# A change to a kernel

A Trainium2 kernel in Tile. Each change is traced through the code before it is run; then its result is given, and at the end why.

## The inputs

From the reference program:

~~~python
D_MODEL = 1024
BATCH = 1
SEQ = 1024
DEPTH = 1
HEAD_DIM = 64
RWKV_WIDTH = D_MODEL // 2
RWKV_HEADS = RWKV_WIDTH // HEAD_DIM
DECAY_LORA = 64
ICLR_LORA = 64
RWKV_GN_EPS = 64e-5
NSA_WIDTH = D_MODEL // 4
NSA_HEADS = NSA_WIDTH // HEAD_DIM
N_BRANCH = 3
CMP_BLOCK = 32
CMP_STRIDE = 16
SEL_BLOCK = 64
SEL_TOPK = 16
WINDOW = 512
MEM_LEN = 256
MEM_WIDTH = D_MODEL // 4
MEM_HEADS = 4
MEM_HEAD_DIM = MEM_WIDTH // MEM_HEADS
MIX_WIDTH = RWKV_WIDTH + NSA_WIDTH + MEM_WIDTH
ROPE_THETA = 500000.0
ROPE_DIM = HEAD_DIM // 4
Q_BLOCK = 128
NORM_EPS = 1e-6
NEG_INF = -1e30
FORCE_SCORE = 1e4
RWKV_SIZES = (RWKV_WIDTH, RWKV_WIDTH, RWKV_WIDTH, RWKV_WIDTH, DECAY_LORA, ICLR_LORA)
NSA_SIZES = (NSA_WIDTH, NSA_WIDTH, NSA_HEADS * N_BRANCH) + (HEAD_DIM,) * 6
MEM_SIZES = (MEM_WIDTH, MEM_WIDTH)
RWKV_COLS = sum(RWKV_SIZES)
NSA_COLS = sum(NSA_SIZES)
MEM_COLS = sum(MEM_SIZES)
IN_COLS = RWKV_COLS + NSA_COLS + MEM_COLS
RET_WIDTH = D_MODEL // 2
RET_HEADS = 4
CONV_GROUPS = 8
def setup_inputs(seed=0):
    out = dict(first_inputs(seed))
    for name, value in second_inputs(seed + 1).items():
        if name != "x":
            out[name + "_2"] = value
    return out
def setup_inputs(seed=0):
    import zlib
    import numpy as np
    out = dict(_drawn_inputs(seed))
    spreads = {}
    factors = {'rwkv_w_up': 8.0,
     'rwkv_ln_b': 4.623,
     'nsa_gate_b': 3.035,
     'ret_gn_w_2': 4.198,
     'norm2_w_2': 2.793,
     'router_g_b_2': 5.733,
     'router_e_b_2': 7.725,
     'final_norm_w_2': 2.856}
    for name, (base, spread) in spreads.items():
        noise = np.random.default_rng([zlib.crc32(name.encode()), seed]).standard_normal(out[name].shape)
        drawn = base * np.exp(spread * noise) if base else spread * noise
        out[name] = jnp.asarray(drawn.astype(out[name].dtype))
    for name, factor in factors.items():
        out[name] = (out[name] * factor).astype(out[name].dtype)
    return out
~~~

## The kernel

This version passes the check below. Parts that the changes do not touch are left out, as marked.

~~~python
import math
from contextlib import ExitStack
import numpy as np
import concourse.bass as bass
import concourse.tile as tile
from concourse import mybir
F32 = mybir.dt.float32
F32R = mybir.dt.float32r
BF = mybir.dt.bfloat16
I32 = mybir.dt.int32
U32 = mybir.dt.uint32
AF = mybir.ActivationFunctionType
OP = mybir.AluOpType
AX = mybir.AxisListType
PSUM = bass.MemoryType.PSUM
T, D, P = 1024, 1024, 128
NT = T // P
KD = D // P
EPS = 1e-6
GN_EPS = 64e-5
NEG = -1e30
CS = 64
NCH = T // CS
HS = 4
NE = 64
CAP = 64
NOV = 32
NCOL = P
NOSLOT = 4096
DR = D + 16
GAMMA = [1.0 - 2.0 ** (-5.0 - h) for h in range(HS)]
def _rope(theta, half, n):
    inv = np.float32(theta) ** (-np.arange(half, dtype=np.float32) / np.float32(half))
    ang = np.arange(n, dtype=np.float32)[:, None] * inv.astype(np.float32)[None, :]
    return np.cos(ang).astype(np.float32), np.sin(ang).astype(np.float32)
# ... lines 36 to 78 left out
_GROUPS = (("causal", "edge", "causalT", "edgeT", "before", "ones"), ("ncos", "nsin", "tcos", "tsin", "tcaus", "gam"),
           ("iota", "slotv"))
_C = _constants()
_late = [k for g in _GROUPS for k in g]
_C = {**{k: v for k, v in _C.items() if k not in _late}, **{k: _C[k] for k in _late}}
_COFF = {}
# ... lines 85 to 88 left out
_GOFF = [_COFF[g[0]][0] for g in _GROUPS] + [_n]
CST = np.ascontiguousarray(np.concatenate(list(_C.values()), 1).astype(np.float32))
def body(tc, a, out, stop=None, dbg=None):
# ... lines 92 to 95 left out
    def pool(name, bufs, space=None, stack=None, **kw):
        if space is not None:
            kw["space"] = space
        if space is not bass.MemoryType.DRAM:
            kw["reuse_waits"] = "tile"
        return (stack or top).enter_context(tc.tile_pool(name=name, bufs=bufs, **kw))
# ... lines 102 to 104 left out
    def banks(stack, name, **tags):
        cur["pool"], cur["tags"] = pool(name, 1, PSUM, stack), tags
    def ps_tile(tag, name):
        n, b = cur["tags"][tag]
        return cur["pool"].tile([P, 512 * n], F32, tag=tag, bufs=b, name=name)
    def PS2(name):
        return ps_tile("p2", name)
    def P1(name):
        return ps_tile("p1", name)
    def Q1(name):
        return ps_tile("q1", name)
# ... lines 116 to 121 left out
    at = pool("at", 1, stack=s2, side="right")
    x0 = rw.tile([P, 3, D], F32, tag="E", name="x0")
    x0 = [x0[:, i] for i in range(3)] + [rw.tile([P, D], F32, tag="GT", name="x3")]
    cst = const.tile([P, _GOFF[0]], F32, name="cst")
# ... lines 126 to 128 left out
    def K(name):
        o, n = _COFF[name]
        return cst[:, o:o + n]
    def late(name):
        o, n = _COFF[name]
        return a["cst"][:, o:o + n]
    ident = K("ident")
    i64 = K("i64")
    maskb = const.tile([P, _GOFF[1] - _GOFF[0]], BF, name="maskb")
    causb, edgeb, causTb, edgeTb, beforeb, onesb = [maskb[:, x * P:(x + 1) * P] for x in range(6)]
    mhalf = const.tile([P, 64], F32, name="mhalf")
    nc.vector.memset(mhalf, -0.5)
    warm = const.tile([P, 1], F32, name="warm")
    nc.scalar.activation(warm, mhalf[:, 0:1], AF.Tanh)
    vec = const.tile([P, 224], F32, name="vec")
    nvec = [0]
    def vcol(n):
        nvec[0] += n
        return vec[:, nvec[0] - n:nvec[0]]
    def cols(src, n, eng=None):
        t = vcol(n)
        (eng or nc.gpsimd).dma_start(t, bass.AP(tensor=src.tensor, offset=src.offset, ap=[[1, P], [P, n]]),
                                     allow_slow_non_contiguous=True)
        return t
    def rsqrt(out_, in_, mul, add, tmp=None):
        n = 1
        for d in in_.shape[1:]:
            n *= d
        nc.vector.tensor_scalar(out_, in_, mul, add, op0=OP.mult, op1=OP.add)
        e = mhalf[0:in_.shape[0], :n]
        if len(in_.shape) > 2:
            e = e.rearrange("p (a b) -> p a b", a=in_.shape[1])
        nc.gpsimd.tensor_tensor(out_, out_, e, op=OP.pow)
    H2 = T // 2
    TH = NT // 2
    lohi = (slice(0, 64), slice(64, 128))
    ring = {"J": ["pj"], "V": ["v"]}
    turn = {"J": 0, "V": 0}
    def ring_tile(kind, name):
        turn[kind] += 1
        return ps_tile(ring[kind][turn[kind] % len(ring[kind])], name)
    def J1(name):
        return ring_tile("J", name)
    def V1(name):
        return ring_tile("V", name)
    def R1(name):
        return ps_tile("r", name)
    def S1(name):
        return ps_tile("s", name)
    def O1(name):
        return ps_tile("o", name)
    def load_w(src, parts, k0=0, kk=KD):
# ... lines 181 to 183 left out
        for h in range(2):
            hi, lo = [wp.tile([P, KD * P // 2], F32R, tag="w" + m, name="w" + m, bufs=4)[:, :g * n]
                      .rearrange("p (k n) -> p k n", k=g) for m in ("hi", "lo")]
            raw = wp.tile([P, KD * P // 2], F32, tag="wraw", name="wraw", bufs=4)[:, :g * n].rearrange("p (k n) -> p k n", k=g)
# ... lines 188 to 196 left out
    def row_rs(wk, xt, **kw):
        ss = wk.tile([P, 1], F32, tag="nss", name="nss", bufs=2)
        junk = wk.tile([P, D], BF, **{**dict(tag="junk", name="junk", bufs=1), **kw})
        nc.scalar.activation(junk, xt, AF.Square, accum_out=ss)
        rs = wk.tile([P, 1], F32, tag="nrs", name="nrs", bufs=2)
        rsqrt(rs, ss, 1.0 / D, EPS)
        return rs
    def row_gain(wk, name, src, bufs=1):
        t = wk.tile([P, D], F32, name=name, bufs=bufs)
        nc.sync.dma_start(t, bass.AP(tensor=src.tensor, offset=src.offset, ap=[[0, P], [1, D]]))
        return t
    def to_T(rows, hi, lo, gcol, t0=0):
        n = len(rows) * P
        t = slice(t0, t0 + n)
        for k in range(KD):
            pt = J1("ptr")
            for i, r in enumerate(rows):
                nc.tensor.transpose(pt[:, i * P:(i + 1) * P], r[:, k * P:(k + 1) * P], ident)
            nc.scalar.activation(hi[:, k, t], pt[:, 0:n], AF.Copy, scale=gcol[:, k:k + 1])
            nc.vector.scalar_tensor_tensor(lo[:, k, t], pt[:, 0:n], gcol[:, k:k + 1], hi[:, k, t].bitcast(F32),
                                           op0=OP.mult, op1=OP.subtract)
    first = []
    def proj(src, parts, hT=None):
        hT = hT or hTs
        n = sum(w for _, w in parts)
        ps = J1("pcm")
        for k, (wh, wl) in enumerate(first.pop() if first else load_w(src, parts)):
            for j, (w, h) in enumerate(((wh, hT[0]), (wh, hT[1]), (wl, hT[0]))):
                nc.tensor.matmul(ps[0:n], w, h[:, k], start=(k == 0 and j == 0), stop=(k == KD - 1 and j == 2))
        return ps[0:n]
# ... lines 227 to 232 left out
    def h_tiles(n=H2):
        return [hp.tile([P, KD, n], F32R, tag=f"h{m}", name=f"hT{m}") for m in "hl"]
    gcin = cols(a["norm_in_g"], KD, nc.scalar)
    memk = res.tile([P, 2, 256], F32, name="memk")
    memv = res.tile([P, 2, 256], F32, name="memv")
    def norm_row(xt):
        nc.vector.tensor_scalar(xt, xt, row_rs(wk1, xt, tag="put", bufs=3), None, op0=OP.mult)
    def norm_in(src, n, gcol, hi, lo):
        for i in range(0, n, 2):
            rows = []
            for j in range(i, i + 2):
                xt = wk1.tile([P, D], F32, tag="xr", name="xr", bufs=2)
                nc.sync.dma_start(xt, src[j * P:(j + 1) * P, :])
                norm_row(xt)
                rows.append(xt)
            to_T(rows, hi, lo, gcol, i * P)
            yield 4
# ... lines 250 to 258 left out
    identb = const.tile([P, P], BF, name="identb")
    nc.vector.tensor_copy(identb, ident)
    mu = cols(a["rwkv_mu"], 17, nc.sync)
    omu = const.tile([P, 17], F32, name="omu")
# ... lines 263 to 271 left out
    hka = const.tile([P, 4], F32, name="hka")
    oka = const.tile([P, 4], F32, name="oka")
    PCa = const.tile([P, 4, NCH], F32, name="PCa")
    edge = const.tile([P, 17], F32, name="edge")
    d_AR = dram.tile([NCH, P, 4, 2, CS], F32, name="d_AR")
    d_BK = dram.tile([NT, P, 4, 2, P], F32, name="d_BK")
    d_VA = dram.tile([NCH, 2, CS, 2, 4, CS], F32, name="d_VA")
    d_gb = dram.tile([NT, P, 2, 4, P], F32, name="d_gb")
    d_y = dram.tile([KD, P, T], F32, name="d_y")
    ch = lambda z: z.rearrange("p (c t) -> p c t", t=CS)
    by_tile = lambda z: z.rearrange("p (n t) -> p n t", t=P)
    def tmp1(name, n=H2, bufs=1, tag=None):
        return wk1.tile([P, n], F32, tag=tag or name, name=name, bufs=bufs)
    def put():
        return tmp1("put", bufs=3)
    def mixed(H, c0, j, t):
        ps = proj(w_in, [(c0, P)])
        m = mu[:, j:j + 1]
        nc.scalar.activation(t, ps, AF.Copy, scale=omu[:, j:j + 1])
        nc.vector.scalar_tensor_tensor(t[:, 1:], ps[:, 0:H2 - 1], m, t[:, 1:], op0=OP.mult, op1=OP.add)
        if H:
            nc.vector.scalar_tensor_tensor(t[:, 0:1], edge[:, j:j + 1], m, t[:, 0:1], op0=OP.mult, op1=OP.add)
        else:
            nc.vector.tensor_copy(edge[:, j:j + 1], ps[:, H2 - 1:H2])
        return t
    def by_token(H, p, x, src):
        pt = V1("pvt")
        for i in range(TH):
            nc.tensor.transpose(pt[:, i * P:(i + 1) * P], src[:, i * P:(i + 1) * P], ident)
        s = put()
        nc.scalar.activation(s, pt, AF.Copy)
        for c in range(2):
            for h in range(2):
                nc.sync.dma_start(d_VA[8 * H + c:8 * H + 8:2, h, :, x, p].rearrange("n t v -> t n v"),
                                  s[lohi[c]].rearrange("t (n h v) -> t n h v", n=TH, h=2)[:, :, h])
    def derive(H, p, lora, tw, rest):
        ts = slice(TH * H, TH * H + TH)
        pc_ = slice(p * P, (p + 1) * P)
        tiles = [slice(i * P, (i + 1) * P) for i in range(TH)]
        up = wk1.tile([P, 2, P], F32, tag="up", name="lup", bufs=2)
# ... lines 312 to 326 left out
        Pw = wk1.tile([P, 8, CS + 1], F32, tag="Pw", name="Pw")
# ... lines 328 to 343 left out
        ri = wk1.tile([P, 8], F32, tag="ri", name="ri")
# ... lines 345 to 383 left out
        def bonus():
            pbn = V1("pbn")
            nc.tensor.matmul(pbn, K("hsum"), r, start=True, stop=True)
            o = put()
            nc.vector.tensor_tensor(o, pbn, v, op=OP.mult)
            nc.sync.dma_start(d_gb[ts, :, 1, p].rearrange("n q t -> q n t"), by_tile(o))
        rest.append(bonus)
    def rwkv_proj(H):
        lora = mixed(H, 2048, 16, tmp1("lora"))
        tw = wk1.tile([65, H2], F32, tag="tw", name="tw")
        nc.vector.memset(tw[64:65], 1.0)
        nc.scalar.activation(tw[0:64], lora[0:64], AF.Tanh)
        yield 5
        rest = []
        for p in range(4):
            yield from derive(H, p, lora, tw, rest)
        rest.pop()()
    N0 = 2176
    M0 = N0 + 908
    ksT = res.tile([P, T], F32R, name="ksT")
    kwT = res.tile([P, T], F32R, name="kwT")
    vsw = res.tile([P, NT, 2, P], F32R, name="vsw")
    gl = res.tile([P, NT, 12], F32, name="gl")
    kcv = res.tile([P, 16 + H2], F32, name="kcv")
    cact = res.tile([P, 64], F32, name="cact")
    kcT, vcm = [[res.tile([P, 64], F32, name=f"{n}{H}") for H in range(2)] for n in ("kcT", "vcm")]
# ... lines 410 to 419 left out
    d_q = dram.tile([NT, P, 4, P], F32, name="d_q")
    d_qn = dram.tile([NT, P, 2, P], F32, name="d_qn")
    d_mq = dram.tile([NT, P, 2, P], F32, name="d_mq")
    d_gate = dram.tile([NT, P, 4, P], F32, name="d_gate")
    def compress(H):
# ... lines 425 to 434 left out
        for g in range(4):
            cw1 = wp.tile([P, KD * P // 2], F32, tag="wraw", name="cw1", bufs=4).rearrange("p (j o) -> p j o", j=8)
# ... lines 437 to 444 left out
        cth = wk1.tile([P, 32], F32, tag="cth", name="cth")
# ... lines 446 to 448 left out
        cw2 = wk1.tile([P, 2, 64], F32, tag="cw2", name="cw2")
# ... lines 450 to 464 left out
    def att_proj(H):
# ... lines 466 to 471 left out
        rope = wk1.tile([P, 2, H2], F32, tag="xr", name="rope", bufs=2)
        for x, n in enumerate(("ncos", "nsin")):
            nc.sync.dma_start(rope[:, x], late(n)[:, cs])
        def turned(src, eng):
            xs, xc = put(), tmp1("xc", tag="kn")
            eng.tensor_tensor(xs, src, rope[:, 1], op=OP.mult)
            eng.tensor_tensor(xc, src, rope[:, 0], op=OP.mult)
            yield 6
            pd = V1("pd")
            nc.tensor.matmul(pd, K("rot"), xs, start=True, stop=True)
            nc.vector.tensor_tensor(xc, pd, xc, op=OP.add)
            return xc
# ... lines 484 to 553 left out
    d_n = dram.tile([2, 4, 8, 4, 32, 32], F32, name="d_n")
    d_t = dram.tile([2, 2, 4, 8, 4, 32, 32], F32, name="d_t")
    AR = rw.tile([P, 2, 4, 3, CS], F32, name="AR")
    TT = rw.tile([P, 2, 4, CS], F32, name="TT")
# ... lines 558 to 560 left out
    def rtile(tag, shape, bufs=1, name=None):
        return rw.tile([P] + shape, F32, tag=tag, name=name or tag, bufs=bufs)
    def inverse(H):
        ts = slice(TH * H, TH * H + TH)
        for p in range(4):
            AB = rtile("BK", [2, H2], name="AB")
# ... lines 567 to 574 left out
            N = rtile("UV", [8, CS], name="N")
# ... lines 576 to 598 left out
    def rwkv_tile(i):
        H, c0 = i // TH, 2 * (i % TH)
        PC = [(p, c) for c in range(2) for p in range(4)]
# ... lines 602 to 604 left out
        BK = rtile("BK", [4, 2, P])
        nc.sync.dma_start(BK, d_BK[i])
        UV = rtile("UV", [2, 2, 4, CS])
# ... lines 608 to 620 left out
        E = rtile("E", [4, 2, 2, 192])
# ... lines 622 to 660 left out
        GT = rtile("GT", [8, P])
        for g in range(2):
# ... lines 663 to 668 left out
            W = rtile("W", [4, 64])
# ... lines 670 to 682 left out
        py = R1("pY")
# ... lines 684 to 705 left out
        Y = rtile("Y", [4 * P])
# ... lines 707 to 740 left out
    one16 = const.tile([16, P], F32R, name="one16")
    nc.vector.tensor_scalar(one16, ident[0:16], 0.0, 1.0, op0=OP.mult, op1=OP.add)
    def finish_heads(i, o, x):
        sqh = at.tile([P, 4, 64], F32, tag="sqh", name="sqh")
        nc.vector.tensor_tensor(sqh, o, o, op=OP.mult)
        st = at.tile([P, 4], F32, tag="st", name="st", bufs=2)
        nc.vector.tensor_reduce(st, sqh, axis=AX.X, op=OP.add)
        rsqrt(st, st, 4.0 / 64, 4 * EPS)
        sg = at.tile([P, 2, P], F32, tag="sg", name="sg", bufs=2)
# ... lines 750 to 760 left out
    def mem_tile(i):
        mq = at.tile([P, 2, P], F32, tag="qn", name="mq")
        nc.sync.dma_start(mq, d_mq[i])
        nm = at.tile([P, 4], F32, tag="nm", name="nm", bufs=2)
        dn = at.tile([P, 4], F32, tag="dn", name="dn", bufs=2)
        prs = []
        for e in range(2):
# ... lines 768 to 772 left out
            pr = at.tile([P, 2, 256], F32, tag="acc", name="prm", bufs=3)
# ... lines 774 to 779 left out
        for e in range(2):
# ... lines 781 to 784 left out
            pT = at.tile([P, 4, P], F32R, tag="pl", name="pTm", bufs=2).bitcast(F32)
# ... lines 786 to 794 left out
        o = at.tile([P, 4, 64], F32, tag="o", name="om", bufs=2)
# ... lines 796 to 799 left out
    def nsa_tile(i):
        H = i // TH
        qd = at.tile([P, 4 * P], F32, tag="acc", name="qd", bufs=3)
        nc.sync.dma_start(qd, d_q[i].rearrange("q h t -> q (h t)"))
        qn = at.tile([P, 2, P], F32, tag="qn", name="qn")
        nc.sync.dma_start(qn, d_qn[i])
        qh = at.tile([P, 4 * P], F32R, tag="qh", name="qh")
        nc.scalar.activation(qh, qd, AF.Copy)
        ql = at.tile([P, 4 * P], F32R, tag="ql", name="ql")
        nc.vector.tensor_sub(ql, qd, qh.bitcast(F32))
        den = at.tile([P, 4, 3], F32, tag="den", name="den", bufs=2)
        b0 = max(0, i - 4)
        sc = at.tile([P, 4, 64], F32, tag="sc", name="sc")
# ... lines 813 to 819 left out
        mc = at.tile([P, 4], F32, tag="mc", name="mc")
# ... lines 821 to 829 left out
        pcT = at.tile([P, 2, P], F32, tag="sqh", name="pcT")
        nc.scalar.activation(pcT, pt[:, 0:256].rearrange("p (c t) -> p c t", c=2), AF.Copy)
        yield 0.5
        o = at.tile([P, 4, 64], F32, tag="o", name="on", bufs=2)
# ... lines 834 to 838 left out
        def weight(br, d):
            nc.vector.tensor_scalar(den[:, :, br], d, 1e-30, None, op0=OP.max)
            nc.vector.reciprocal(den[:, :, br], den[:, :, br])
            nc.vector.tensor_tensor(den[:, :, br], den[:, :, br], gl[:, i].rearrange("p (h b) -> p h b", b=3)[:, :, br],
                                    op=OP.mult)
            return den[:, :, br:br + 1].to_broadcast([P, 4, 64])
        nc.vector.tensor_tensor(o, o, weight(0, den[:, :, 0]), op=OP.mult)
        yield 0.5
        mx = at.tile([P, 2, 4, 2], F32, tag="mx", name="mx")
        sm = at.tile([P, 2, 4, 2], F32, tag="sm", name="sm")
        for br, kT in enumerate((ksT, kwT)):
# ... lines 850 to 869 left out
            if len(cut) > 2:
                m, mb = at.tile([P, 4], F32, tag="mc", name="m"), mx[:, br]
                nc.vector.tensor_tensor(m, mb[:, :, 0], mb[:, :, 1], op=OP.min)
                nc.vector.tensor_tensor(mb, m[:, :, None].to_broadcast([P, 4, 2]), mb, op=OP.subtract)
                nc.scalar.activation(mb, mb, AF.Exp)
                nc.vector.tensor_tensor(sm[:, br], sm[:, br], mb, op=OP.mult)
                nc.vector.tensor_tensor(sm[:, br, :, 0], sm[:, br, :, 0], sm[:, br, :, 1], op=OP.add)
                nc.vector.tensor_copy(mb[:, :, 0], m)
        mm = at.tile([P, 2, 8], F32R, tag="mm", name="mm")
# ... lines 879 to 885 left out
        nms = at.tile([16, P], F32, tag="qn", name="nms")
        nc.vector.tensor_copy(nms, pt[0:16, 0:P])
        yield 0.204
        for br, kT in enumerate((ksT, kwT)):
            s0 = b0 if br else 0
            nmb = at.tile([16, 4, P], F32R, tag="nmb", name="nmb")
            nc.vector.tensor_tensor(nmb, nms[:, None, :].to_broadcast([16, 4, P]),
                                    nsel[:, br, :, None].to_broadcast([16, 4, P]), op=OP.mult)
            po = O1("poT")
            def with_v(b, ph, pl):
                for p_ in (ph, pl):
                    nc.tensor.matmul(po, vsw[:, b, br], p_, start=(b == s0 and p_ is ph), stop=(b == i and p_ is pl))
            ready = None
            for b in range(s0, i + 1):
                ps = S1("pS")
                blk = kT[:, b * P:(b + 1) * P]
                mask = causTb if b == i else edgeTb if br == 1 and b == i - 4 else None
                nc.tensor.matmul(ps, blk, qh, start=True, stop=False)
                nc.tensor.matmul(ps, blk, ql, start=False, stop=False)
# ... lines 905 to 908 left out
                ph = at.tile([P, 4 * P], F32R, tag="ph", name="ph", bufs=2)
                nc.scalar.activation(ph, ps, AF.Exp)
                pl, pf = at.tile([P, 4 * P], F32R, tag="pl", name="pl", bufs=2), at.tile([P, 4 * P], F32, tag="acc", name="pf", bufs=3)
# ... lines 912 to 921 left out
            oS = at.tile([P, 4 * P], F32R, tag="pl", name="oS", bufs=2).bitcast(F32)
# ... lines 923 to 929 left out
            t = at.tile([P, 4, 64], F32, tag="sqh", name="ob")
# ... lines 931 to 934 left out
    def recur(H):
        yield from inverse(H)
        for i in range(TH * H, TH * H + TH):
            yield from rwkv_tile(i)
        yield from ends.pop()
    def attend(H):
        for i in range(TH * H, TH * H + TH):
            yield from mem_tile(i)
            yield from nsa_tile(i)
    d_x1 = dram.tile([NT, P, D], F32, name="d_x1")
    d_y2 = dram.tile([KD, P, T], F32, name="d_y2")
    d_x2 = dram.tile([T, DR], F32, name="d_x2")
    w_in2 = a["w_in_2"][0]
    keep = const
    Sst = keep.tile([P, HS, P], F32, name="Sst")
    hist = keep.tile([P, 4, 2], F32, name="hist")
    rcon = keep.tile([P, _GOFF[3] - _GOFF[2]], F32, name="rcon")
    nc.gpsimd.dma_start(rcon, a["cst"][:, _GOFF[2]:_GOFF[3]])
    rc = {k: rcon[:, _COFF[k][0] - _GOFF[2]:_COFF[k][0] - _GOFF[2] + _COFF[k][1]] for k in _GROUPS[2]}
    ex = keep.tile([P, NT, 2], F32, name="ex")
    rank = keep.tile([P, NT, 2], F32, name="rank")
    cnt = [keep.tile([P, NE], F32, name=f"cnt{H}") for H in range(2)]
    idx0 = keep.tile([P, NE // 2], F32, name="idx0")
    idx2 = keep.tile([P, NE // 2], I32, name="idx2")
    idxt = keep.tile([P, NE // 2], I32, name="idxt")
    ovr2 = keep.tile([CAP, NOV], I32, name="ovr2")
    ovrt = keep.tile([CAP, NOV], I32, name="ovrt")
    eov = keep.tile([1, NOV + 1], I32, name="eov")
# ... lines 963 to 974 left out
    def out_proj(wk, H, wsrc, ysrc, rsrc, order, then=None):
        cs = slice(H2 * H, H2 * H + H2)
        rows = [wk.tile([P, D], F32, tag="rr", name="rr", bufs=4) for _ in range(TH)]
        def parts(g):
            ys = []
            for k in range(2):
                yh, yl = [wk.tile([P, H2], F32R, tag=f"y{m}", name=f"y{m}", bufs=4) for m in "hl"]
                yr = wp.tile([P, H2], F32, tag="wraw", name="yr", bufs=4)
                nc.sync.dma_start(yr, ysrc[2 * g + k, :, cs])
                nc.scalar.activation(yh, yr, AF.Copy)
                nc.vector.tensor_sub(yl, yr, yh.bitcast(F32))
                ys.append((yh, yl))
            return ys
# ... lines 988 to 1013 left out
    def close_first(H, wk, wg=None):
        gf = row_gain(wg or wk, "g", a["norm_final_g"])
        rows = yield from out_proj(wk, H, a["w_out"][0], d_y, lambda i: a["x"][0, i * P:(i + 1) * P, :], (2, 3, 0, 1))
        for i, rr in enumerate(rows):
            n = TH * H + i
            nc.vector.scalar_tensor_tensor(rr, rr, row_rs(wk, rr), gf, op0=OP.mult, op1=OP.mult)
            nc.sync.dma_start(d_x1[n], rr)
            if "x1" in dbg:
                nc.sync.dma_start(dbg["x1"][n * P:(n + 1) * P], rr)
            nc.scalar.activation(rr, rr, AF.Copy, scale=row_rs(wk, rr))
        return rows
    proj_ = proj
    def turn_rows(rows):
        h2 = h_tiles()
        to_T(rows, *h2, gc1)
        return h2
    def second_mixer(H, h2):
        proj = lambda src, parts: proj_(src, parts, h2)
        ts, cs = slice(TH * H, TH * H + TH), slice(H2 * H, H2 * H + H2)
        with ExitStack() as st:
            wk = pool("wkE", 1, stack=st)
            def tmp(name, bufs=1, tag=None):
                return wk.tile([P, H2], F32, tag=tag or name, name=name, bufs=bufs)
            rope = wk.tile([P, 2, H2], F32, name="rope2")
# ... lines 1038 to 1040 left out
            tcaus = wk.tile([P, P], F32, name="tcaus")
            nc.sync.dma_start(tcaus, late("tcaus"))
            def turned(h, x, gam):
                ps = proj(w_in2, [(512 * x + h * P, P)])
                xs, xc = tmp("xs", 2), tmp(f"qk{x}", 2)
                nc.vector.tensor_tensor(xc, ps, rope[:, 0], op=OP.mult)
                for o, r in zip(lohi, lohi[::-1]):
                    nc.vector.tensor_tensor(xs[o], ps[r], rope[r, 1], op=OP.mult)
                nc.gpsimd.tensor_tensor(xc, xs, xc, op=OP.add)
                nc.gpsimd.tensor_tensor(by_tile(xc), by_tile(xc), gam[:, x, None, :].to_broadcast([P, TH, P]),
                                        op=OP.mult)
                return xc
            def by_token(src, name):
                pt = V1("pbt")
                for n in range(TH):
                    nc.tensor.transpose(pt[:, n * P:(n + 1) * P], src[:, n * P:(n + 1) * P], ident)
                t = tmp(name, 2)
                nc.scalar.activation(t, pt, AF.Copy)
                return t
            def retention(h):
                gam = wk.tile([P, 2, P], F32, tag="gam", name="gam", bufs=2)
                nc.sync.dma_start(gam, gamd[:, :, h])
                qT = turned(h, 0, gam)
                yield 6
                kT = turned(h, 1, gam)
                yield 6
                v = tmp("xs", 2)
# ... lines 1068 to 1077 left out
            def drive(g):
                behind = rest.pop() if rest else iter(())
                for c in g:
                    yield c
                    yield next(behind, 0)
                for c in behind:
                    yield c
            def retain(h, qT, kT, kt, vt, sg):
# ... lines 1086 to 1097 left out
                for n, t in enumerate(tl):
# ... lines 1099 to 1101 left out
                    if (H, n) == (1, TH - 1):
                        break
                    dst = St[:, tl[n + 1]] if n + 1 < TH else Sst[:, h]
                    if first:
                        nc.vector.tensor_scalar(dst, pv[:, t], g128, None, op0=OP.mult)
                    else:
                        nc.vector.tensor_tensor(dst, pv[:, t], St[:, t], op=OP.add)
                        nc.vector.tensor_scalar(dst, dst, g128, None, op0=OP.mult)
# ... lines 1110 to 1116 left out
                bs = wk.tile([P, TH, 6], F32, tag="bs", name="bs", bufs=2)
                mv = wk.tile([P, TH, 2], F32, tag="mv", name="mv", bufs=2)
# ... lines 1119 to 1121 left out
                rs = wk.tile([P, TH], F32, tag="rs", name="rs", bufs=2)
                rsqrt(rs, mv[:, :, 1], 4.0, 4 * EPS)
                rt = tmp("sT", 1)
                for n, t in enumerate(tl):
                    nc.vector.tensor_scalar(rt[:, t], po[:, t], mv[:, n, 0:1], rs[:, n:n + 1], op0=OP.subtract,
                                            op1=OP.mult)
                yield 2
# ... lines 1129 to 1134 left out
            def conv(c):
                u, acc = tmp("cu", 2, "xs"), tmp("ca", 2, "kt")
                cu = wk.tile([P, H2 + 2], F32, tag="cc", name="cc")
                nc.scalar.activation(u, proj(w_in2, [(3072 + c * P, P)]), AF.Copy)
                yield 5
                if H:
                    nc.vector.tensor_copy(cu[:, 0:2], hist[:, c])
                else:
                    nc.vector.memset(cu[:, 0:2], 0.0)
                nc.vector.tensor_tensor(cu[:, 2:], proj(w_in2, [(2560 + c * P, P)]), u, op=OP.mult)
# ... lines 1145 to 1157 left out
    def router(wk, H):
        ts = slice(TH * H, TH * H + TH)
        n8, n2, n1, m64 = [P, TH, 8], [P, TH, 2], [P, TH], [P, 2, 2, NE]
        def tmp(shape, name, dt=F32):
            return wkR.tile(shape, dt, name=name)
        L, rs = tmp([P, TH, 72], "L"), tmp(n1, "rs4")
        m8, ix, oh, es, m8e, ixe = [tmp(n8, n, U32 if n[0] == "i" else F32) for n in ("m8", "ix", "oh", "es", "m8e", "ixe")]
        gs = tmp(n1, "gs")
        Ms = tmp([P, TH, NE], "Msb", BF)
        work = wkR.tile([P, D], F32, tag="g", name="work")
        Mall = work[:, 0:512].rearrange("p (t c e) -> p t c e", t=TH, c=2)
        O = work[:, 512:768].rearrange("p (t c e) -> p t c e", t=2, c=2)
        rk = work[:, 768:1024].rearrange("p (t c e) -> p t c e", t=2, c=2)
        sel, earlier = tmp([P, 2, 8, 8], "sel"), tmp([P, 2, NE], "earlier")
        Vall = tmp([P, TH, 2, NE], "Vall")
        pi = O1("pidx")
        gl8 = L[:, :, 0:8]
        def tile_(i, rr, c):
# ... lines 1176 to 1178 left out
            tT = wk.tile([P, 4, P], F32, tag="tT", name="tT", bufs=2)
            for k in range(4):
                nc.scalar.activation(tT[:, k], pt[:, k * P:(k + 1) * P], AF.Copy, scale=gc2[:, 4 * c + k:4 * c + k + 1])
            if c:
                junk = wk.tile([P, D], BF, tag="junk", name="junk")
# ... lines 1184 to 1213 left out
            M, V = Mall[:, q], Vall[:, q]
# ... lines 1215 to 1233 left out
            nc.vector.tensor_reduce(rank[:, n], rk, axis=AX.X, op=OP.add)
            nc.vector.tensor_tensor(O, iota[:, None, None, 0:CAP].to_broadcast(m64), rank[:, n, :, None].to_broadcast(m64),
                                    op=OP.is_equal)
            if i == TH - 1:
                if H:
                    nc.vector.tensor_tensor(cnt[1], pk[:, 2 * NE:3 * NE], cnt[0], op=OP.add)
                else:
                    nc.vector.tensor_copy(cnt[0], pk[:, 2 * NE:3 * NE])
            yield
# ... lines 1243 to 1247 left out
        def last():
            if H == 0:
                nc.vector.tensor_scalar(idx0, pi[:, 0:NE // 2], float(NOSLOT), None, op0=OP.add)
            else:
                nc.vector.tensor_tensor(idx2, pi[:, 0:NE // 2], idx0, op=OP.add)
                nc.vector.tensor_scalar(idxt, idx2, 1, None, op0=OP.arith_shift_right)
            pe_ = tmp(n8, "pe")
            nc.vector.tensor_tensor(pe_, gl8, m8[:, :, 0:1].to_broadcast(n8), op=OP.subtract)
            nc.scalar.activation(pe_, pe_, AF.Exp)
            pg, se, st = tmp(n1, "pg"), tmp(n1, "se"), tmp(n1, "st2")
            nc.vector.tensor_reduce(pg, pe_, axis=AX.X, op=OP.add)
            nc.vector.reciprocal(pg, pg)
            nc.vector.tensor_tensor(pe_, m8e, m8e[:, :, 0:1].to_broadcast(n8), op=OP.subtract)
            nc.scalar.activation(pe_, pe_, AF.Exp)
            nc.vector.tensor_reduce(se, pe_, axis=AX.X, op=OP.add)
# ... lines 1263 to 1268 left out
            G = tmp(n2, "G")
# ... lines 1270 to 1272 left out
            nc.vector.tensor_copy(w[:, :, 1], G[:, :, 0])
            nc.vector.tensor_tensor(w[:, :, 2], G[:, :, 1], G[:, :, 0], op=OP.subtract)
            with nc.allow_non_contiguous_dma(reason="a few words per row"):
                nc.scalar.dma_start(d_x2[H2 * H:H2 * H + H2, D:].rearrange("(n p) o -> p n o", p=P), w)
            rsw[0] = w[:, 0, 2:3]
        return tile_, last
    def overflow():
        if True:
            scr, rings, used = mk.tile([P, D], F32, tag="xT", name="scr"), {}, [0]
            def tmp(shape, name, dt=F32, bufs=1):
                w = int(np.prod(shape[1:]))
                ring = rings.setdefault(name, [])
                if len(ring) < bufs:
# ... lines 1286 to 1291 left out
                    ring.append(t)
                else:
                    ring.append(ring.pop(0))
                return ring[-1]
# ... lines 1296 to 1307 left out
            xb = tmp([P, NE], "xb")
            nc.vector.tensor_tensor(xb, inc, x0, op=OP.subtract)
            yield
            ef = tmp([1, NOV + 1], "ef")
# ... lines 1312 to 1343 left out
            for n in range(NT):
                O, Cm = tmp([P, 2, CAP], "mv"), tmp([P, 2, NOV], "Cv")
                so, sc = [P, 2, CAP], [P, 2, NOV]
                nc.vector.tensor_tensor(O, iota[:, None, 0:CAP].to_broadcast(so), sf[:, n, :, None].to_broadcast(so),
                                        op=OP.is_equal)
                nc.vector.tensor_tensor(Cm, iota[:, None, 0:NOV].to_broadcast(sc), col[:, n, :, None].to_broadcast(sc),
                                        op=OP.is_equal)
                nc.vector.tensor_tensor(Cm, Cm, slotv[:, n, :, None].to_broadcast(sc), op=OP.mult)
                for c in range(2):
                    nc.tensor.matmul(pi[0:CAP, 0:NOV], O[:, c], Cm[:, c], start=(n + c == 0), stop=(n == NT - 1 and c == 1))
            nc.vector.tensor_scalar(ovr2, pi[0:CAP, 0:NOV], float(NOSLOT), None, op0=OP.add)
            nc.vector.tensor_scalar(ovrt, ovr2, 1, None, op0=OP.arith_shift_right)
    def close_second(H, behind=None):
        wk = wkX
        if H == 0:
            rwt[0] = wkR.tile([P, KD, 72], F32, name="rwt")
# ... lines 1360 to 1366 left out
        def step():
            for g in list(flow):
                if next(g, 1):
                    flow.remove(g)
        def then(*tile):
            step()
            if tile:
                i, rr, c = tile
                if c:
                    nc.sync.dma_start(d_x2[(TH * H + i) * P:(TH * H + i + 1) * P, 0:D], rr)
                flow.append(tile_(*tile))
            return 0.5
# ... lines 1379 to 1385 left out
    def weave(*streams, until=()):
        live = [[t0, n, g, rate] for n, (g, t0, rate) in enumerate(streams)]
        wait = set(until) or set(range(len(streams)))
        while wait:
            s = min(live, key=lambda z: z[:2])
            c = next(s[2], None)
            if c is None:
                live.remove(s)
                wait.discard(s[1])
            else:
                s[0] += c * s[3]
    def first_stage(H):
        if H:
            hTs[:] = h_tiles()
            yield from norm_in(a["x"][0, H2 * H:H2 * H + H2], TH, gcin, *hTs)
        yield from rwkv_proj(H)
    def chain(*gens):
        for g in gens:
            yield from g
    def narrow(g, J, V):
        ring.update(J=J, V=V)
        yield from g
    def third_stage(H):
        with ExitStack() as st:
            rows = yield from close_first(H, pool("wkD", 1, stack=st))
            h2 = turn_rows(rows)
        yield 6
        yield from second_mixer(H, h2)
# ... lines 1414 to 1426 left out
    wA = pool("wA", 1, stack=pm, side="right")
# ... lines 1428 to 1432 left out
    def keep_rows():
        got.append((yield from close_first(1, wkX, wkR)))
# ... lines 1435 to 1437 left out
    SLOTS = ["A"] * 3 + ["hh", "hl"] + ["B"] * 2 + ["C"] * 2 + (["A"] * 3 + ["B"] * 2 + ["C"] * 2) * (3 * NE // 7)
    FIRST = [(0, 0), (0, 1), (2, 0), (1, 0), (1, 1), (2, 1), (1, 2), (3, 0), (3, 1)]
    wB = {}
    npc = [0]
    def piece(slot):
        pl, tag, n = {"A": (wA, "mw", 3), "B": (wB.get("B"), "mw", 2), "C": (wB.get("C"), "mw", 2)}.get(slot, (hp, slot, 1))
        return pl.tile([P, 4096], F32, tag=tag, name="mw", bufs=n)
    def load_piece(e, j, after=None, t=None):
        src = a[("w_gate_2", "w_up_2", "w_down_2")[j]][0][e]
        if t is None:
            t = piece(SLOTS[npc[0]])
            npc[0] += 1
            if npc[0] <= 3:
                after = idx0
        if after is not None:
            nc.gpsimd.tensor_copy(t[:, 0:1], after[:, 0:1])
        nc.sync.dma_start(t, src.rearrange("(p k) n -> p (k n)", p=P))
        return t
    early = {FIRST[n]: load_piece(*FIRST[n]) for n in range(3)}
    def load_early():
        for n in FIRST[3:5]:
            early[n] = load_piece(*n)
            yield 1
    def load_more(rr):
        sw.close()
        for m in "CB":
            wB[m] = pool("w" + m, 1, stack=pm)
        for n in FIRST[5:8]:
            early[n] = load_piece(*n, after=rr[:, D - 1:] if n == FIRST[7] else None)
    weave((close_second(1, load_more), 0, 1), (load_early(), 15, 15))
    early[FIRST[8]] = load_piece(*FIRST[8], after=rsw[0])
# ... lines 1469 to 1472 left out
    mk = pool("mk", 1, stack=pm)
    xgs = [mk.tile([P, DR], F32, name=f"xg{j}") for j in range(2)]
    for t in xgs:
        nc.gpsimd.memset(t, 0.0)
    def turn_slots(xg, n, g=0):
        xT = (wkR if g % 2 else mk).tile([P, KD, n], F32, tag="g" if g % 2 else "xT", name="xT")
        yield xT
        for q in range(2):
            px = P1("pxT")
            for k in range(4):
                nc.tensor.transpose(px[:, k * n:(k + 1) * n], xg[0:n, 4 * q + k:D:KD], ident[0:n, 0:n])
            sl = slice(4 * q, 4 * q + 4)
            nc.vector.tensor_tensor(xT[:, sl], px[:, 0:4 * n].rearrange("p (k t) -> p k t", k=4),
                                    g28[:, sl, None].to_broadcast([P, 4, n]), op=OP.mult)
            yield
    def scales(xg, n, second):
        rq, gt = mk.tile([CAP, 2, 2], F32, tag="rq", name="rq", bufs=2), mk.tile([P, 2], F32, tag="gt", name="gt", bufs=2)
        for h in range(n // CAP):
            r = lohi[h]
            nc.vector.tensor_scalar(rq[:, 0, h:h + 1], xg[r, D:D + 1], 0.5, None, op0=OP.mult)
            nc.vector.scalar_tensor_tensor(rq[:, 1, h:h + 1], xg[r, D:D + 1], 0.5, xg[r, D:D + 1],
                                           op0=OP.mult, op1=OP.mult)
            for o in lohi:
                nc.vector.scalar_tensor_tensor(gt[o, h:h + 1], xg[r, D + 2:D + 3], second[r], xg[r, D + 1:D + 2],
                                               op0=OP.mult, op1=OP.add)
        return rq, gt
    def ffn_in(xT, rq, pieces, h, up):
        ph_ = Q1("pgu")
        for k in range(KD):
            for s in range(2):
                nc.tensor.matmul(ph_[lohi[s]], xT[:, k], pieces[s][:, k * 512:(k + 1) * 512],
                                 start=(k == 0), stop=(k == KD - 1))
        th = wkR.tile([CAP, 512], F32, tag=("rwt", "Vall")[h], name="mth")
        nc.scalar.activation(th, ph_[0:64], AF.Tanh, scale=rq[:, 0, h:h + 1])
        nc.vector.scalar_tensor_tensor(th, th, 1.0, ph_[0:64], op0=OP.add, op1=OP.mult)
        nc.vector.scalar_tensor_tensor(up[lohi[h]], th, rq[:, 1, h:h + 1], ph_[64:128], op0=OP.mult, op1=OP.mult)
    def up_tile():
        return mk.tile([P, 512], F32, tag="up", name="up")
    yos = []
    def turn_up(up, n=P, tag=None):
        phT = P1("phT")
        for k in range(4):
            nc.tensor.transpose(phT[:, k * n:(k + 1) * n], up[0:n, k:512:4], ident[0:n, 0:n])
        hT = (wkR if tag else mk).tile([P, 4, n], F32, tag=tag or "hT", name="hT")
        nc.scalar.copy(hT, phT[:, 0:4 * n].rearrange("p (k t) -> p k t", k=4))
        return hT
    def ffn_out(hT, piece, gt, b, h, last=False):
        py = [PS2("pyd")] * 2
        if last:
            py = [ps_tile("s2", "pyd")[:, 0:512] for _ in range(2)]
        for k in range(4):
            for s in range(2):
                nc.tensor.matmul(py[s][lohi[s]], hT[:, k, lohi[h]], piece[:, k * 1024 + s * 512:k * 1024 + s * 512 + 512],
                                 start=(k == 0), stop=(k == 3))
        if not yos:
            yo = mk.tile([P, 2, 2, D], F32R, tag="ten", name="yo")
            yos.extend(yo[:, j] for j in range(2))
        y = yos[b][lohi[h]]
        for s, o in enumerate(lohi):
            nc.scalar.activation(y[:, 0, 512 * s:512 * s + 512], py[s][o], AF.Copy, scale=gt[o, h:h + 1])
        for s, o in enumerate(lohi):
            nc.vector.scalar_tensor_tensor(y[:, 1, 512 * s:512 * s + 512], py[s][o], gt[o, h:h + 1],
                                           y[:, 0, 512 * s:512 * s + 512].bitcast(F32), op0=OP.mult, op1=OP.subtract)
    def onehot(w, sh, n=P):
        for i in range(w.shape[1]):
            nc.gpsimd.tensor_scalar(w[0:n, i], iota[0:n], sh[0:n, i:i + 1], None, op0=OP.is_equal)
        return w
    def spread_one(ps, w, yo, n=P, start=True):
        for s in range(2):
            cs = slice(512 * s, 512 * s + 512)
            for x in range(2):
                nc.tensor.matmul(ps[:, cs], w[0:n], yo[0:n, x, cs], start=(start and x == 0), stop=(x == 1))
    def spread(sh, yo, q, n=P):
        w = onehot(mk.tile([P, TH, P], F32R, tag="wt", name="wt", bufs=2), sh[:, TH * q:TH * q + TH], n)
        for i in range(TH):
            ps, x2 = ps_tile("s2", "psp"), x2s[TH * q + i]
            spread_one(ps, w[:, i], yo, n)
            nc.vector.tensor_tensor(x2, ps, x2, op=OP.add)
            yield
    def gather(xg, gidx):
        nc.gpsimd.indirect_dma_start(
            out=xg, out_offset=None, in_=d_x2[:, :],
            in_offset=bass.IndirectOffsetOnAxis(ap=gidx, axis=0), bounds_check=T - 1, oob_is_err=False)
    def tokens(idx, n, name, m):
        f = mk.tile([P, m], F32, name=name)
        nc.vector.tensor_copy(f[0:n], idx)
        sh = mk.tile([P, m, NT], F32, name=name + "s")
        nc.vector.tensor_tensor(sh[0:n], f[0:n, :, None].to_broadcast([n, m, NT]),
                                first[0:n, None, :].to_broadcast([n, m, NT]), op=OP.subtract)
        return f, sh
    def choice(o, f, idx):
        nc.vector.scalar_tensor_tensor(o, f, -2.0, idx, op0=OP.mult, op1=OP.add)
    NPAIR = NE // 2
    first = mk.tile([P, NT], F32, name="first")
    nc.vector.tensor_scalar(first, iota[:, 0:NT], float(P), None, op0=OP.mult)
    tf, tsh = tokens(idxt, P, "tf", NPAIR)
    second = mk.tile([P, NPAIR], F32, name="second")
    choice(second, tf, idx2)
    over = overflow()
    x2s = []
    def all_of(turn):
        xT = next(turn)
        for _ in turn:
            pass
        return xT
    def weights(e, js):
        return [early.pop((e, j)) if (e, j) in early else load_piece(e, j) for j in js]
    ready = {}
    def turned(g):
        turn = turn_slots(xgs[g % 2], P, g)
        xTs[g] = next(turn)
        return turn
    def enter(g):
        sc = scales(xgs[g % 2], P, second[:, g:g + 1])
        if g + 2 < NPAIR:
            gather(xgs[g % 2], idxt[:, g + 2:g + 3])
        up = up_tile()
        ffn_in(xTs[g][:, :, lohi[0]], sc[0], weights(2 * g, range(2)), 0, up)
        ready[g] = sc, up
    xTs = {}
    def pair(g):
        (rq, gt), up = ready.pop(g)
        todo = chain(*[spread(tsh[:, g - 1], yos[1 - g % 2], h) for h in range(2)]) if g else iter(())
        def some(n):
            for _ in range(n):
                next(todo, None)
        ffn_in(xTs.pop(g)[:, :, lohi[1]], rq, weights(2 * g + 1, range(2)), 1, up)
        some(2)
        hT = turn_up(up)
        enter(g + 1)
        if g == 0:
            for x in ("hh", "hl"):
                t = piece(x).rearrange("p (n d) -> p n d", n=4)
# ... lines 1606 to 1608 left out
                    x2s.append(t[:, i])
            for _ in over:
                pass
        turn = iter(())
        downs = [weights(2 * g + h, [2])[0] for h in range(2)]
        if g + 2 < NPAIR:
            turn = turned(g + 2)
        some(2)
        next(turn, None)
        ffn_out(hT, downs[0], gt, g % 2, 0)
        some(2)
        ffn_out(hT, downs[1], gt, g % 2, 1)
        some(2)
        next(turn, None)
        for _ in turn:
            pass
    def last_pair(g):
        (rq, gt), up = ready.pop(g)
        src = a["final_norm_w_2"]
        nc.sync.dma_start(gfin, bass.AP(tensor=src.tensor, offset=src.offset, ap=[[0, P], [1, D]]))
        todo = chain(*[spread(tsh[:, g - 1], yos[1 - g % 2], h) for h in range(2)])
        def some(n):
            for _ in range(n):
                next(todo, None)
        ins = weights(2 * g + 1, range(2))
        downs = [weights(2 * g + h, [2])[0] for h in range(2)]
        some(2)
        ffn_in(xTs.pop(g)[:, :, lohi[1]], rq, ins, 1, up)
        some(2)
        hT = turn_up(up)
        some(8)
        return [(hT, downs[h], gt, g % 2, h, h == 1) for h in range(2)]
    with tc.manual_schedule(engines={mybir.EngineType.Pool}):
        for g in range(2):
            gather(xgs[g], idxt[:, g:g + 1])
        early[0, 2] = load_piece(0, 2, xgs[0], mk.tile([P, 4096], F32, tag="ten", name="ten"))
        for g in range(2):
            for _ in turned(g):
                pass
        enter(0)
        for g in range(2):
            pair(g)
    gfin = xgs[1 - NPAIR % 2][:, 0:D]
    with tc.manual_schedule(engines={mybir.EngineType.PE, mybir.EngineType.DVE, mybir.EngineType.Pool}):
        for g in range(2, NPAIR - 1):
            pair(g)
        lastout = last_pair(NPAIR - 1)
        n_ov = nc.values_load(eov[0:1, NOV:NOV + 1], min_val=0, max_val=NOV)
        with tc.For_i(0, n_ov, 1) as j:
            ev = nc.values_load(eov[0:1, bass.ds(j, 1)], min_val=0, max_val=NE - 1)
            ic = mk.tile([CAP, 2], I32, tag="ic", name="ic")
            nc.vector.tensor_copy(ic[:, 0:1], ovrt[:, bass.ds(j, 1)])
            nc.vector.tensor_copy(ic[:, 1:2], ovr2[:, bass.ds(j, 1)])
            gather(xgs[NPAIR % 2][0:CAP], ic[:, 0:1])
            f, sh = tokens(ic[:, 0:1], CAP, "of", 1)
            c2 = mk.tile([P, 1], F32, name="c2")
            choice(c2[0:CAP], f[0:CAP], ic[:, 1:2])
            xT, (rq, gt) = all_of(turn_slots(xgs[NPAIR % 2], CAP)), scales(xgs[NPAIR % 2], CAP, c2)
            pieces = []
            for w in ("w_gate_2", "w_up_2", "w_down_2"):
                pieces.append(piece("A"))
                nc.sync.dma_start(pieces[-1], a[w][0][bass.ds(ev, 1)].rearrange("o (p k) n -> p (o k n)", p=P))
            b = NPAIR % 2
            up = up_tile()
            ffn_in(xT, rq, pieces, 0, up)
            ffn_out(turn_up(up, CAP, "Vall"), pieces[2], gt, b, 0)
            for q in range(2):
                for _ in spread(sh[:, 0], yos[b], q, CAP):
                    pass
        yo = yos[1 - NPAIR % 2]
        def final(i, x2):
            ps = ps_tile("s2", "psp")
            by_pe = i % 2 == 0
            if by_pe:
                for s in range(2):
                    nc.tensor.matmul(ps[:, 512 * s:512 * s + 512], ident, x2[:, 512 * s:512 * s + 512], start=True, stop=False)
            yield
            spread_one(ps, hot[:, i], yo, start=not by_pe)
            if not by_pe:
                nc.vector.tensor_tensor(x2, ps, x2, op=OP.add)
                ps = x2
            ss, rs = [mk.tile([P, 1], F32, tag=m, name=m, bufs=4) for m in ("nss", "nrs")]
            junk = mk.tile([P, D], BF, tag="wt", name="junk", bufs=2)
            nc.scalar.activation(junk, ps, AF.Square, accum_out=ss)
            nc.gpsimd.tensor_scalar(rs, ss, 1.0 / D, EPS, op0=OP.mult, op1=OP.add)
            nc.gpsimd.tensor_tensor(rs, rs, mhalf[:, 0:1], op=OP.pow)
            yield
            nc.vector.scalar_tensor_tensor(x2, ps, rs, gfin, op0=OP.mult, op1=OP.mult)
            nc.sync.dma_start(out[0, i * P:(i + 1) * P, :], x2)
            yield
        hot = onehot(wkR.tile([P, NT, P], F32R, tag="g", name="wt"), tsh[:, NPAIR - 1])
        for z in lastout:
            ffn_out(*z)
        pe.close()
        banks(pm, "psF", s2=(2, 4))
        fin = [final(i, x2) for i, x2 in enumerate(x2s)]
        for st in (0, 0, 1, 1, 2, 0, 2, 3, 1, 3, 4, 2, 4, 5, 3, 5, 6, 4, 6, 7, 5, 7, 6, 7):
            next(fin[st])
    pm.close()
    s3.close()
    top.close()
_INS = ['x', 'mem', 'norm_in_g', 'w_in', 'rwkv_mu', 'rwkv_w0', 'rwkv_w_up', 'rwkv_a0', 'rwkv_a_up', 'rwkv_k_k',
# ... lines 1711 to 1714 left out
def kernel(**inputs):
# ... lines 1716 to 1719 left out
    for name in _INS + ["cst"]:
        arr = CST if name == "cst" else np.ascontiguousarray(inputs[name])
        arrays[f"in_{name}_dram"] = arr
        args[name] = nc.dram_tensor(f"in_{name}_dram", arr.shape, mybir.dt.from_np(arr.dtype),
                                    kind="ExternalInput").ap()
    out = nc.dram_tensor("out_0_dram", (1, T, D), F32, kind="ExternalOutput").ap()
# ... lines 1726 to 1730 left out
~~~

## The check

Each version is built for the chip and then run in the instruction-level simulator with its race detector on. The run must end, and the outputs must be finite and agree with the reference within bounds. A version can fail by a data race, a semaphore race, a deadlock, NaN or inf, wrong values, a read of memory that it has not written, or a refusal by the build. The simulator fills memory that was never written with NaN and refuses most reads of bytes that still belong to an earlier tile. Tile gives a tile its slot at its first write; tiles of one tag take their slots in the order in which the code first writes them, while other ready work may be reordered; a deadlock over slots is found when the kernel is built. The race detector takes semaphore waits and drains, with what follows from them, as order. Queue order serves between TensorE's matmuls and transposes, except in the row-tile case below; on another engine it does not order a compute instruction's write after an earlier compute instruction's read, whatever the distance. It also counts as data races, when nothing orders them, two engines on one PSUM bank and 32-partition quadrant, reads included; two matmuls from different row tiles of one tiling mode into one bank and quadrant; and two Pool instructions in which different Q7 cores both read or both write the same 16 partitions, the cores being counted from each operand's start partition. A wait on an engine's compute instruction covers its earlier compute instructions. Most reads of SBUF or PSUM bytes last written under another tensor's name are refused, padding included.

## Change 1, to the kernel above

~~~diff
--- before.py
+++ after.py
@@ -1530,9 +1530,11 @@
         y = yos[b][lohi[h]]
         for s, o in enumerate(lohi):
             nc.scalar.activation(y[:, 0, 512 * s:512 * s + 512], py[s][o], AF.Copy, scale=gt[o, h:h + 1])
-        for s, o in enumerate(lohi):
-            nc.vector.scalar_tensor_tensor(y[:, 1, 512 * s:512 * s + 512], py[s][o], gt[o, h:h + 1],
-                                           y[:, 0, 512 * s:512 * s + 512].bitcast(F32), op0=OP.mult, op1=OP.subtract)
+        def low():
+            for s, o in enumerate(lohi):
+                nc.vector.scalar_tensor_tensor(y[:, 1, 512 * s:512 * s + 512], py[s][o], gt[o, h:h + 1],
+                                               y[:, 0, 512 * s:512 * s + 512].bitcast(F32), op0=OP.mult, op1=OP.subtract)
+        return low
     def onehot(w, sh, n=P):
         for i in range(w.shape[1]):
             nc.gpsimd.tensor_scalar(w[0:n, i], iota[0:n], sh[0:n, i:i + 1], None, op0=OP.is_equal)
@@ -1599,6 +1601,9 @@
         ffn_in(xTs.pop(g)[:, :, lohi[1]], rq, weights(2 * g + 1, range(2)), 1, up)
         some(2)
         hT = turn_up(up)
+        turn = turned(g + 2) if g + 2 < NPAIR else iter(())
+        next(turn, None)
+        some(1)
         enter(g + 1)
         if g == 0:
             for x in ("hh", "hl"):
@@ -1609,19 +1614,15 @@
                     x2s.append(t[:, i])
             for _ in over:
                 pass
-        turn = iter(())
         downs = [weights(2 * g + h, [2])[0] for h in range(2)]
-        if g + 2 < NPAIR:
-            turn = turned(g + 2)
+        low = ffn_out(hT, downs[0], gt, g % 2, 0)
         some(2)
         next(turn, None)
-        ffn_out(hT, downs[0], gt, g % 2, 0)
-        some(2)
-        ffn_out(hT, downs[1], gt, g % 2, 1)
-        some(2)
-        next(turn, None)
+        some(3)
+        low()
         for _ in turn:
             pass
+        ffn_out(hT, downs[1], gt, g % 2, 1)()
     def last_pair(g):
         (rq, gt), up = ready.pop(g)
         src = a["final_norm_w_2"]
@@ -1671,7 +1672,7 @@
             b = NPAIR % 2
             up = up_tile()
             ffn_in(xT, rq, pieces, 0, up)
-            ffn_out(turn_up(up, CAP, "Vall"), pieces[2], gt, b, 0)
+            ffn_out(turn_up(up, CAP, "Vall"), pieces[2], gt, b, 0)()
             for q in range(2):
                 for _ in spread(sh[:, 0], yos[b], q, CAP):
                     pass
@@ -1698,7 +1699,7 @@
             yield
         hot = onehot(wkR.tile([P, NT, P], F32R, tag="g", name="wt"), tsh[:, NPAIR - 1])
         for z in lastout:
-            ffn_out(*z)
+            ffn_out(*z)()
         pe.close()
         banks(pm, "psF", s2=(2, 4))
         fin = [final(i, x2) for i, x2 in enumerate(x2s)]
~~~

### Trace

1. Hunks in order.
 - `ffn_out`: the two ScalarE writes of `y[:, 0, ...]` stay. The two VectorE writes of `y[:, 1, ...]` move into a closure `low`, which is returned. Touches `py` (PSUM tag "p2", or "s2" when `last`), `gt` and `yos[b]` (tag "ten").
 - `pair`, first part: `turned(g + 2)`, one `next(turn)` and `some(1)` now come before `enter(g + 1)`, hence before the `if g == 0` block. Touches `xgs[g % 2]`, tag "xT" or "g", and PSUM "p1".
 - `pair`, second part: the old `turned` goes. `low()` of slot half 0 comes after `some(2)`, `next(turn)` and `some(3)`. The second `ffn_out` comes last.
 - Overflow loop and `lastout`: each call is followed by `()`.

2. Does every caller run `low`? In `pair` half 0 runs `low()` and half 1 ends in `()`. The overflow loop and `for z in lastout: ffn_out(*z)()` also call it. Both halves of `yo` are written before `spread_one` of the next pair reads `yo[0:n, x, cs]` for x = 0, 1. The closure's names are arguments or locals of its own call, so nothing is rebound.

3. Does holding `py` longer block tag "p2"? `low()` of half 0 precedes the next `PS2("pyd")` in code. Between them come spreads (tag "s2"), transposes (tag "p1") and weaker VectorE work. None asks for a "p2" tile, so even one slot is enough. VectorE reads one PSUM tensor, `py`; its other inputs are `gt` and `y[:, 0]` in SBUF, as before. The ACT and DVE accesses to that tile are ordered by the `y[:, 0]` dependency and the bank tracking.

4. Number of spread steps. `spread` yields TH = 4 times and two are chained, so 8. Old: 2+2+2+2. New: 2, 1, 2, 3 = 8. For g = 1 these read `yos[1 - 1]`, written in pair 0; for g = 2 they read `yos[1]`. All 8 precede pair g+1, which rewrites `yos[1 - g % 2]`. At g = 0 `todo` is empty and `x2s` is not needed yet, so `some(1)` ahead of the `x2s` fill is harmless.

5. Is `xgs[g % 2]` filled before the earlier turn? `enter(g)` issues `gather(xgs[g % 2], idxt[:, g + 2:g + 3])`, one pair earlier for g ≥ 1, and before `pair(0)` for g = 0. `enter(g + 1)` reads and regathers the other buffer, `xgs[(g + 1) % 2]`, whose transposes ended before pair g. So pair 1 turns `xgs[1]` for row 3 while `enter(2)` uses `xgs[0]`. The contents are right.

6. Slots of xT in the steady state. Even g takes `mk` tag "xT", a pool of bufs 1; odd g takes `wkR` tag "g". At g = 4, xT(6) needs the slot of xT(4), whose last read is `ffn_in(xTs.pop(g)[:, :, lohi[1]], ...)`, ahead of `turned(g + 2)`. `enter(5)` reads xT(5) in the other pool. Closed for g = 2 to 29; for g = 30 `iter(())` is used, and `last_pair` does not call `turned`.

7. Is anything else in tag "xT"? Yes: `scr, rings, used = mk.tile([P, D], F32, tag="xT", name="scr"), {}, [0]` in `overflow`. It is 4096 bytes per partition in the same single slot. `over = overflow()` only makes the generator; the printed consumer is `for _ in over: pass` in `pair(0)`. Before the change the first writes in this tag ran xT(0), scr, xT(2), xT(4). There xT(0) was finished by the half-1 `ffn_in`, scr came next, and `turned(2)` followed the `over` loop.

8. After the change, by hand at g = 0. `turned(2)` runs the generator to `yield xT`, with no write. `next(turn, None)` then runs q = 0: four transposes into a "p1" tile and the VectorE write `xT[:, 0:4]`. That first write gives xT(2) the only slot of "xT". `enter(1)` follows, then `for _ in over`, whose first write to scr must wait for the release of xT(2). The order within the tag is fixed as xT(0), xT(2), scr.

9. When is xT(2) released? All its accessors must be done: the q = 1 write later in pair 0, `ffn_in(xTs[2][:, :, lohi[0]], ...)` from `enter(2)` in pair 1, and the half-1 `ffn_in` in pair 2. So the whole overflow computation has to be postponed past pair 2's matmuls.

10. Can the schedule postpone it so far? Queues outside Pool may be reordered in the first block, so this is tested on slots. The overflow code ends in matmuls into `pi[0:CAP, 0:NOV]`, a PSUM tile whose operands `O` and `Cm` come from `tmp`. The tag of `pi` and the carving of scr inside `tmp` are in left-out lines. Of the remaining views, `xb` feeds that chain. The printed PSUM helpers used in this phase are "p1", "q1", "p2" and "s2", and first writes inside a tag follow code order:
 - If `pi` is a "p1" tile, later `pxT` tiles queue behind it, and q = 1 of xT(2) is such a tile.
 - If "q1", `enter(2)`'s `pgu` queues behind it, and that matmul is a reader of xT(2).
 - If "p2", `ffn_out` of pair 0 queues behind it, its down weights stay held, and the piece slots that later weights need are not freed.
 With few buffers, each of the three closes a loop: xT(2) release, scr, `pi`, a tile needed to finish xT(2).

11. Pool may add a second edge. Both pairs sit in `tc.manual_schedule(engines={mybir.EngineType.Pool})`, so any Pool instruction of overflow on scr stands in front of pair 1's `onehot` and `enter(2)`'s gather. Whether such an instruction exists is left out. PE and DVE of pair 2 are likewise held to code order in the second block. Neither is needed once the PSUM edge holds.

12. Weighing. The closure, spread count, gather buffers and weights close. The fault is the early first write of xT(2) ahead of scr in a one-slot tag, while xT(2)'s last readers lie two pairs after scr's use. Tile tracks the slot, so corruption or a stale read is not expected; the wait is kept and cannot be met. The hidden tag of `pi` is the one uncertainty. The forecast is a deadlock over slots, found when the kernel is built.

Verdict before the run: it deadlocks (chance of passing: 8 in 100).

### Result

The version deadlocked.

~~~text
DeadlockException: Deadlock detected!
Tile scr_14747 (needed by I-14748, InstTensorScalarPtr from kernel.py::1297) is waiting for a slot of tag 'xT' of pool 'mk' (bufs=1); all of that tag's slots are held by xT_14695.
Tile pgu_15068 (needed by I-15069, InstMatmult from kernel.py::1503) is waiting for a slot of tag 'q1' of pool 'psM' (bufs=1); all of that tag's slots are held by pgu_14969.
Tile mw_15142 (needed by I-15143, InstDMACopy from kernel.py::1454) is waiting for a slot of tag 'mw' (without tag= or offset=, a tile's tag is its name) of pool 'wA' (bufs=3); all of that tag's slots are held by mw_14965, mw_14967, mw_14990.
Tile mw_15236 (needed by I-15237, InstDMACopy from kernel.py::1454) is waiting for a slot of tag 'mw' (without tag= or offset=, a tile's tag is its name) of pool 'wB' (bufs=2); all of that tag's slots are held by mw_14992, mw_15064.
Tile mw_15312 (needed by I-15313, InstDMACopy from kernel.py::1454) is waiting for a slot of tag 'mw' (without tag= or offset=, a tile's tag is its name) of pool 'wC' (bufs=2); all of that tag's slots are held by mw_15066, mw_15140.
If the tiles on a line above must be live at the same time, raise bufs= for their tag or give some of them another tag.
  line 1727, in kernel: with tile.TileContext(nc) as tc:
~~~

## Trying a fix

Steps 7 to 9 found it: `scr_14747` waits for `mk`'s single `xT` slot, held by `xT_14695`, the xT(2) of `pair(0)`. The `pgu` line (`q1`) and three `mw` lines report other waits. A repair must put xT(2)'s first write after `over` at g = 0 only.

~~~diff
--- before.py
+++ after.py
@@ -1603,5 +1603,6 @@
         hT = turn_up(up)
         turn = turned(g + 2) if g + 2 < NPAIR else iter(())
-        next(turn, None)
+        if g:
+            next(turn, None)
         some(1)
         enter(g + 1)
@@ -1615,4 +1616,5 @@
             for _ in over:
                 pass
+            next(turn, None)
         downs = [weights(2 * g + h, [2])[0] for h in range(2)]
         low = ffn_out(hT, downs[0], gt, g % 2, 0)
~~~

At g = 0 `turned(2)` still makes its tile early but writes nothing, so the tag's first writes run xT(0), scr, xT(2), as in the passing kernel. Every later pair keeps the early turn, where the previous tile of its tag was last read by the half-1 `ffn_in`. The number of turn steps is unchanged. The remaining risk is a second fault hidden by this one, in the delayed `low()` or the Pool, PE and DVE code order; none is found in the printed lines. Chance of passing: 88 in 100.

The patched version passed the check.

The run confirms the order cure; the patched version was not run on a chip. The patch cures the fault and gives up only the early q = 0 half at g = 0. Its two hunks were tested together. A separate tag for `scr` would also part the two, if 4096 more bytes per partition could be freed, so "A repair must put xT(2)'s first write after `over`" is too strict; that form was not run. "Every later pair keeps the early turn" is too wide: pairs 1 to 29 do, as pair 30 gets `iter(())` and `last_pair` turns nothing.

## Why change 1 failed

The rules that decide the case are that a slot is taken at the first write and that first writes of one tag follow code order, both stated in the check; the one-slot limit stands in the code and the message. Before the change, `turned(g + 2)` stood after `for _ in over`, so the scratch took its slot and gave it back before xT(2) was first written.

On a chip. The build stops while the instructions are being ordered, so no program exists and nothing reaches a chip.

The trace in hindsight. Steps 7 to 9 decided it, and they hold. Step 10's closing edge was conditional on the unseen tag of `pi`, and step 11's on left-out Pool instructions. Counting the loads makes `pgu_14969` the `pgu` of `enter(2)`, and it already holds `q1`, which speaks against the "q1" branch as written. The message names neither `p1` nor `p2`, so the exact closing edge stays open. Recounts hold: 2 + 1 + 2 + 3 = 8 spread steps, and scr is 4096 bytes per partition. The patched version keeps the closure, the spread counts and, for g = 1 to 29, the early turn, which supports steps 2 to 6.

To carry over. When a tile's first write is moved earlier, list every other user of its tag, including scratch inside generators consumed later, and check that, with the slots the tag has, the moved tile's last use can finish without anything that waits for the overtaken tile.
